# A change to a kernel

A Trainium2 kernel in raw Bass. Each change is traced through the code before it is run; then its result is given, and at the end why.

## The inputs

From the reference program:

~~~python
D_MODEL = 1024
BATCH = 1
SEQ = 512
DEPTH = 2
RMS_EPS = 1e-6
ROPE_THETA = 500000.0
HEAD_DIM = 64
ROPE_DIMS = HEAD_DIM // 4
Q_BLOCK = 128
NEG_INF = -1e30
MLSTM_HEADS = 4
MLSTM_HEAD_DIM = D_MODEL // 2 // MLSTM_HEADS
MLSTM_W = MLSTM_HEADS * MLSTM_HEAD_DIM
MLSTM_CHUNK = 64
CONV_WIDTH = 4
DIFF_HEADS = 4
DIFF_HEAD_DIM = D_MODEL // 2 // DIFF_HEADS // 2
DIFF_W = DIFF_HEADS * 2 * DIFF_HEAD_DIM
NSA_HEADS = D_MODEL // HEAD_DIM
NSA_KV_HEADS = 4
NSA_HEAD_DIM = HEAD_DIM
NSA_Q_W = NSA_HEADS * NSA_HEAD_DIM
NSA_KV_W = NSA_KV_HEADS * NSA_HEAD_DIM
CMP_BLOCK = 32
CMP_STRIDE = 16
CMP_HIDDEN = 256
SEL_BLOCK = 64
N_SEL = 6
N_LOCAL = 2
WINDOW = 256
NSA_Q_BLOCK = 32
FORCE_SCORE = 1e4
FFN_HIDDEN = -(-8 * D_MODEL // (3 * 256)) * 256
EVEN_SPLITS = (2 * MLSTM_W, MLSTM_W, MLSTM_W, MLSTM_HEADS, MLSTM_HEADS, DIFF_W, DIFF_W, DIFF_W)
ODD_SPLITS = (NSA_Q_W,) + (NSA_KV_W,) * 6 + (3 * NSA_HEADS,)
kernel_name = "hybrid_mlstm_diffattn_nsa_swiglu"
~~~

The reference program's inputs, by name, type and shape:

~~~text
x: float32 [1, 512, 1024]
l0_mix_norm: float32 [1024]
l0_w_in: float32 [1024, 3592]
l0_conv_w: float32 [4, 1024]
l0_b_igate: float32 [4]
l0_b_fgate: float32 [4]
l0_mlstm_norm: float32 [4, 128]
l0_lam_q1: float32 [64]
l0_lam_k1: float32 [64]
l0_lam_q2: float32 [64]
l0_lam_k2: float32 [64]
l0_diff_norm: float32 [4, 128]
l0_w_out: float32 [1024, 1024]
l0_ffn_norm: float32 [1024]
l0_w_gate: float32 [1024, 2816]
l0_w_up: float32 [1024, 2816]
l0_w_down: float32 [2816, 1024]
l1_mix_norm: float32 [1024]
l1_w_in: float32 [1024, 2608]
l1_cmp_pos_k: float32 [32, 64]
l1_cmp_w1_k: float32 [2048, 256]
l1_cmp_w2_k: float32 [256, 64]
l1_cmp_pos_v: float32 [32, 64]
l1_cmp_w1_v: float32 [2048, 256]
l1_cmp_w2_v: float32 [256, 64]
l1_b_gate: float32 [16, 3]
l1_w_out: float32 [1024, 1024]
l1_ffn_norm: float32 [1024]
l1_w_gate: float32 [1024, 2816]
l1_w_up: float32 [1024, 2816]
l1_w_down: float32 [2816, 1024]
final_norm: float32 [1024]
~~~

## The kernel

This version passes the check below. Parts that the changes do not touch are left out, as marked.

~~~python
from contextlib import ExitStack
import concourse.bass as bass
from concourse import mybir
ALU = mybir.AluOpType
ACT = mybir.ActivationFunctionType
AX = mybir.AxisListType
F32 = mybir.dt.float32
F32R = mybir.dt.float32r
P = 128
D = 1024
T = 512
KT = D // P
TT = T // P
# ... lines 14 to 20 left out
NCMP, CPAD = 31, 32
# ... lines 22 to 33 left out
def shape_constants():
# ... lines 35 to 51 left out
    n = np.arange(CPAD)
    for i in range(TT):
        seen = (n[None, :] < NCMP) & (16 * n[None, :] + 31 <= i * P + r[:, None])
        c[:, K_CADD + i * CPAD:K_CADD + (i + 1) * CPAD] = np.where(seen, 0.0, -BIG)
        if i == 0:
            c[:, K_VIS:K_VIS + CPAD] = seen
# ... lines 58 to 134 left out
NSETS = TT * 2 * HEADS
# ... lines 136 to 149 left out
BATCHES = NSETS // 8
def batch_tiles(b):
    return set_tiles(*set_of(8 * b)[0:2])
ROUNDS = []
for _b in range(BATCHES):
    _step = 4 if batch_tiles(_b) >= 3 else 8
    ROUNDS += [range(_n, _n + _step) for _n in range(8 * _b, 8 * _b + 8, _step)]
LAST_ROUND = [max(k for k, sets in enumerate(ROUNDS) if sets[0] // 8 == b) for b in range(BATCHES)]
def round_of(n):
    return next(k for k, sets in enumerate(ROUNDS) if n in sets)
def sets_in(k):
    return ROUNDS[k] if 0 <= k < len(ROUNDS) else range(0)
def score_bank(n):
    sets = ROUNDS[round_of(n)]
    r = n - sets[0]
    return r if len(sets) == 4 else r // 4 * 2 + r % 2
def score_column(n):
    sets = ROUNDS[round_of(n)]
    return 256 * ((n - sets[0]) // 2 % 2) if len(sets) == 8 else 0
def scores_seen(n):
    sets = ROUNDS[round_of(n)]
    return n + 1 if len(sets) == 4 else n // 4 * 4 + 4
def maxima_before(n):
    k = round_of(n)
    before = ROUNDS[k - 1]
    return before[0] + len(before) // 2 * (1 + score_bank(n) // 2)
def probs_column(n):
    return 256 * (n // 8 % 2) if batch_tiles(n // 8) <= 2 else 0
VALUE_STEPS = []
for _b in range(BATCHES):
    _w = batch_tiles(_b)
    _first = 2 if _w >= 3 and _b < 7 else _w
    VALUE_STEPS += [(LAST_ROUND[_b] + 2 + (s >= _first), _b, s) for s in range(_w)]
def values_in(k):
    return [(b, s) for at, b, s in VALUE_STEPS if at == k]
def values_end(b):
    return max(at for at, c, _ in VALUE_STEPS if c == b)
def ended_in(k):
    return [b for b in range(BATCHES) if values_end(b) == k]
END_ROUND = values_end(BATCHES - 1) + 1
TAKES = []
for _b in range(BATCHES):
    _count = {1: 4, 2: 2}.get(batch_tiles(_b), 1)
    TAKES += [(_n, _count) for _n in range(8 * _b, 8 * _b + 8, _count)]
TAKE_OF = {first + k: t for t, (first, count) in enumerate(TAKES) for k in range(count)}
# ... lines 195 to 201 stand in the diff
for _k in range(END_ROUND + 1):
    TURNS += [("probs", t) for t in takes_in(_k - 1)] + [("sums", b) for b in ended_in(_k - 1)]
TURN_AT = {turn: p for p, turn in enumerate(TURNS)}
def turn_column(n):
    first, _ = TAKES[TAKE_OF[n]]
    return (n - first) * batch_tiles(n // 8) * P
def gain_at(n, m, it=0):
    c = GAIN[n] + m
    return slice(c, c + 1) if isinstance(it, int) else bass.ds(it * 2 + c, 1)
def tile_at(m, it=0, step=2):
    return slice(m * T, (m + 1) * T) if isinstance(it, int) else bass.ds(it * (step * T) + m * T, T)
def trunk(nc, A, consts, out):
    with ExitStack() as ctx:
        at = [(nc.sbuf_base + 31) // 32 * 32]
        def place(name, width, dt=F32, offset=None):
            o = at[0] if offset is None else offset
            if offset is None:
                at[0] += (4 * width + 31) // 32 * 32
            return nc.alloc_sbuf_tensor_at(name, [P, width], dt, offset=o)[:, :]
        sems = {}
        def S(name):
            if name not in sems:
                sems[name] = ctx.enter_context(nc.semaphore(name))
            return sems[name]
        kc = place("shape_constants", K_END)
        par = place("feature_params", PROWS)
        hT = place("residual", KT * T)
        y_at = at[0]
        yh = place("y_high", KT * T, F32R)
        yl = place("y_low", KT * T, F32R)
        rinv = place("rinv", T)
        raw = [place(f"raw{s}", UNIT) for s in range(RAW)]
        wh = [place(f"w_high{s}", UNIT, F32R) for s in range(SPL)]
        wl = [place(f"w_low{s}", UNIT, F32R) for s in range(SPL)]
        tmp = [place(f"work{s}", 516) for s in range(4)]
        rcol = place("rcol", 4)
        msq = place("msq", 4)
        ssx = place("ssx", 4)
        bif = place("bias_if", 2)
        bgate = place("bias_gate", 48)
        lams = place("lam_sums", 2)
        lame = place("lam_exps", 2)
        neglam = place("neg_lambda", 4)
        w2k = place("w2k", 256)
        w2v = place("w2v", 128)
        ucol = place("u_col", 16)
        densq = place("den_sq", 4)
        em2col = place("exp_neg2m_col", 16)
        hss = place("head_sumsq", 32)
        hrc = place("head_rms", 32)
# ... lines 252 to 258 stand in the diff
        arena = (at[0] + 127) // 128 * 128
        assert arena + 4 * 2 * HT * T <= nc.sbuf_usable_end, (arena + 4 * 2 * HT * T, nc.sbuf_usable_end)
        def row(name, first, rows, dt=F32):
            return place(name, rows * T, dt, arena + 4 * first * T)
        qk = row("qk_m", 0, 8)
        vm = place("v_m", 4 * VMW, F32, arena + 4 * 8 * T)
        so = row("sig_o", 13, 4)
        qd = row("q_d", 17, 4)
        kd = row("k_d", 21, 4)
        vd = row("v_d", 25, 4)
        sn = [row(f"step{s}", 29 + s, 1) for s in range(8)]
        decay = [row("decay0", 13, 3), row("decay1", 29, 3), row("decay2", 25, 4)]
        nmb = row("neg_m_rows", 37, 4)
        pT = [row(f"diff_probs_T{s}", 41 + s, 1) for s in range(2)]
        osb = [place(f"head_rows{s}", P, F32, arena + 4 * (43 * T + s * P)) for s in range(2)]
        osq = place("head_squares", P, F32, arena + 4 * (43 * T + 2 * P))
        mixh = [row("mix_high_m", 4, 4, F32R), row("mix_high_d", 21, 4, F32R)]
        mixl = [row("mix_low_m", 0, 4, F32R), row("mix_low_d", 17, 4, F32R)]
        xnat = row("x_rows", 29, 8)
        grow = row("gate_rows", 29, 8)
        prow = row("param_rows", 37, 1)
        lamv = row("lam_vectors", 38, 1)
        xsq = row("x_squares", 39, 2)
        ipre, fpre = row("i_pre", 41, 1)[0:4, :], row("f_pre", 42, 1)[0:4, :]
        gsum, godd = row("gate_sums", 43, 1)[0:64, :], row("gate_odd", 40, 1)[0:64, :]
        Gh = row("ffn_high", 0, HT, F32R)
        Gl = row("ffn_low", HT, HT, F32R)
        qraw = row("q_raw", 0, 8)
        gpre = row("gate_pre", 31, 1)[0:48, :]
        selm = row("sel_mask", 0, 4)
        tk = row("topk_work", 4, 2)
        qrot = row("q_rot", 8, 8)
        ksd = row("k_sel_dup", 16, 4)
        kwd = row("k_win_dup", 20, 4)
        vsw = row("v_sel_win", 24, 4)
        oacc = row("o_rows", 28, 8)
        kvd = [row("k_cmp_dup", 28, 4), row("v_cmp_dup", 32, 4)]
        kph = row("cmp_in_high", 36, 4, F32R)
        kpl = row("cmp_in_low", 40, 4, F32R)
        sr = [row(f"score{s}", r, 1) for s, r in enumerate((6, 41, 7, 40, 36, 37, 38, 39))]
        eT = [place(f"probs_T{s}", 8 * T, F32, y_at + 4 * 8 * T * s) for s in range(2)]
        osum = [row(f"branch_sums{s}", 42 + s, 1) for s in range(2)]
        vcb = row("vc_blocks", 42, 2)
        vhid = [row(f"v_hidden{s}", 28 + s, 1) for s in range(2)]
        cT = [row(f"cmp_probs_T{i}", 36 + i, 1) for i in range(TT)]
        hrow = row("hidden_rows", 30, 1)
        hg = place("h_gained", KT * T, F32, y_at)
        oh, ol = row("o_high", 8, 8, F32R), row("o_low", 16, 8, F32R)
        orow = place("out_rows", KT * T, F32, y_at + 4 * KT * T)
        abank = [ctx.enter_context(nc.psum_tensor(f"acc{b}", [P, T], F32)) for b in range(ABANKS)]
        aux = ctx.enter_context(nc.psum_tensor("aux", [P, 4, T], F32))
        ident = kc[:, K_IDENT:K_IDENT + P]
        ones = kc[:, K_ONES:K_ONES + P]
        ropec, ropes = kc[:, K_ROPEC:K_ROPEC + T], kc[:, K_ROPES:K_ROPES + T]
        FIN = [[abank[2], abank[3]], [aux[:, 2, :], aux[:, 3, :]], [abank[1], aux[:, 1, :]], [abank[2], abank[3]]]
        SCORE = [aux[:, 0, :], aux[:, 1, :], abank[2][:, :], abank[3][:, :]]
        TURN = [aux[:, 2, :], aux[:, 3, :], abank[1][:, :]]
        TR = abank[2][:, 0:P]
        OUT = [abank[3][:, :], aux[:, 2, :]]
        def num(k):
            return (qk if k < 4 else qd)[:, (k % 4) * T:(k % 4 + 1) * T]
        def step(n):
            return (n // 16, n % 16 // 4, n % 4)
        def decay_of(h, i):
            if h == 3:
                return sn[3] if i == 3 else decay[2][:, block_at(4) + block_at(i):block_at(4) + block_at(i + 1)]
            return decay[h][:, block_at(i):block_at(i + 1)]
        def v_dst(name, i):
            if name == "VD":
                return vd[:, tcol(i)].rearrange("p (h n) -> p h n", n=P)
            return vm[:, i * VMW:(i + 1) * VMW].rearrange("p (h n) -> p h n", n=P + 1)[:, :, 0:P]
        def rows(name):
            return A[name].rearrange("(k p) n -> p k n", p=P)
        w_in0, w_in1 = rows("l0_w_in"), rows("l1_w_in")
        w_out = [rows("l0_w_out"), rows("l1_w_out")]
        w_gate = [rows("l0_w_gate"), rows("l1_w_gate")]
        w_up = [rows("l0_w_up"), rows("l1_w_up")]
        w_down = [rows("l0_w_down"), rows("l1_w_down")]
        w1 = {"C1K": rows("l1_cmp_w1_k"), "C1V": rows("l1_cmp_w1_v")}
        def ps(tile):
            b = BANK[tile][0]
            return abank[b] if b < ABANKS else aux[:, b - ABANKS, :]
        def col(m, n=P):
            return slice(m * n, (m + 1) * n)
        def tcol(m):
            return slice(m * T, (m + 1) * T)
        def bank_free(tile):
# ... lines 346 to 403 left out
        def scores_at(n):
            c, w = score_column(n), batch_tiles(n // 8) * P
            return SCORE[score_bank(n)][:, c:c + w]
        def probs_at(n):
            c, w = probs_column(n), batch_tiles(n // 8) * P
            return sr[n % 8][:, c:c + w]
        def take_probs(eng, t):
            n, count = TAKES[t]
# ... lines 412 to 426 left out
        def _(sp):
# ... lines 428 to 469 left out
            for i in range(1, TT):
# ... lines 471 to 480 left out
            for i in range(TT):
# ... lines 482 to 484 left out
            sp.wait_ge(S("out_done"), 16 * TT)
        @block.tensor
        def _(pe):
# ... lines 488 to 508 left out
            def token_unit(u, tiles, j, fresh=False, behind=None):
                s = u % SPL
                unit_split(u)
                for i, tile in enumerate(tiles):
# ... lines 513 to 521 left out
                    if i == TT - 1:
# ... lines 523 to 525 left out
                    if behind:
                        behind(i)
            def gate_spread(i):
                if i == 0:
                    pe.wait_ge(S("gate_rows"), 7)
                    pe.wait_ge(S("consts_in"), 16)
                    for t in range(TT):
# ... lines 533 to 560 left out
            def norm_columns(n):
                pe.wait_ge(S("sq_sum"), 9 * n)
                for i in range(TT):
# ... lines 564 to 580 left out
            def first_tokens(i):
                tile = ("VD", i)
                wait_bank(pe, tile)
                for k in range(2):
# ... lines 585 to 588 left out
                    if i < TT - 1:
# ... lines 590 to 594 left out
                if i == TT - 1:
# ... lines 596 to 619 left out
            for j in range(4):
                token_unit(AT["VM", j], [("VM", i) for i in range(4)], j, behind=gate_spread if j == 3 else None)
# ... lines 622 to 656 left out
            def values(n):
                m, h, i = step(n)
                if n == 0:
                    for k in range(TT):
                        wait_taken(pe, ("VD", k))
                if n == 16:
                    for k in range(TT):
# ... lines 664 to 767 left out
            def last_tile(u0):
# ... lines 769 to 798 left out
                for i in range(TT):
# ... lines 800 to 866 left out
            def cmp_scores(i):
# ... lines 868 to 872 left out
                for h in range(HEADS):
                    a = slice(64 * (h % 2), 64 * (h % 2) + 64)
                    q = slice((h // 2) * T + i * P, (h // 2) * T + (i + 1) * P)
                    mm = pe.matmul(aux[:, h % 2, (h // 2) * CPAD:(h // 2 + 1) * CPAD], qraw[a, q],
                                   kcd[a, (h // 4) * CPAD:(h // 4 + 1) * CPAD], start=True, stop=True)
# ... lines 878 to 887 left out
            def cmp_sum(i):
                pe.wait_ge(S("c_probsT"), i + 1)
                if i == 0:
                    pe.wait_ge(S("vcb"), 1)
                for g in range(GROUPS):
                    tile = ("OC", 2 * i + g // 2)
                    if g % 2 == 0:
                        wait_bank(pe, tile)
                    mm = pe.matmul(ps(tile)[:, col(g % 2, 256)], cT[i][:, col(g)], vcb[:, col(g, 256)],
                                   start=True, stop=True)
                    if g % 2:
                        mm.then_inc(S("c_sum"), 1)
            def set_scores(n):
# ... lines 901 to 908 left out
                else:
                    pe.wait_ge(S("c_masked"), TT)
# ... lines 911 to 916 left out
            for j in range(4):
                token_unit(FIRST["VSW"] + j, [("VSW", i) for i in range(4)], j)
                if j == 0:
                    hidden_turn("C1V")
                    wait_taken(pe, ("GT", 0))
                    for i in range(TT):
# ... lines 923 to 939 left out
            def wait_turn_bank(turn):
                p = TURN_AT[turn]
                if p < 2:
                    pe.wait_ge(S("c_probsT"), TT)
                elif p == 2:
                    wait_taken(pe, ("OC", 7))
                else:
# ... lines 947 to 949 left out
                    else:
                        pe.wait_ge(S("sums_taken"), k + 1)
            def take_turn(t):
                first, count = TAKES[t]
                wait_turn_bank(("probs", t))
                for n in range(first, first + count):
                    pe.wait_ge(S("s_exp"), n + 1)
                    c, probs = turn_column(n), probs_at(n)
                    for s in range(batch_tiles(n // 8)):
                        mm = pe.transpose(turn_bank(("probs", t))[:, c + s * P:c + (s + 1) * P], probs[:, col(s)], ident)
                    mm.then_inc(S("s_turned"), 1)
            def set_values(b, s):
                i, win, h = set_of(8 * b)
                keys, tiles = set_keys(i, win), set_tiles(i, win)
                if s == 0:
                    for t in range(TAKE_OF[8 * b + 7] - 1, TAKE_OF[8 * b + 7] + 1):
                        wait_probs(pe, t)
                    wait_bank(pe, ("OB", b))
                probs = eT[b % 2].rearrange("p (h t) -> p h t", t=T)
                for g in range(2):
                    v = (keys.start // P + s) * T + 256 * win + (h // 4 + g) * HD
                    mm = pe.matmul(ps(("OB", b))[64 * g:64 * g + 64, :].rearrange("p (h q) -> p h q", q=P),
                                   vsw[:, v:v + HD], probs[:, 4 * g:4 * g + 4, col(s)],
                                   start=(s == 0), stop=(s == tiles - 1))
                if s == tiles - 1:
                    mm.then_inc(S("s_sum"), 1)
            def sums_turn(b):
                wait_taken(pe, ("OB", b))
                wait_turn_bank(("sums", b))
                for a in range(4):
                    mm = pe.transpose(turn_bank(("sums", b))[:, col(a)], osum[b % 2][:, col(a)], ident)
                mm.then_inc(S("sums_turned"), 1)
            def rows_turn(q):
                i, half = TT - 1 - q // 2, q % 2
                pe.wait_ge(S("o_added"), 8 if i >= 2 else 12 if i == 1 else 15 + half)
                if q < 4:
                    pe.wait_ge(S("s_max"), NSETS)
                else:
                    pe.wait_ge(S("mix_low"), MIXED + q - 3)
                for m in range(4):
                    f = i * D + (4 * half + m) * P
                    mm = pe.transpose(SCORE[q % 4][:, col(m)], oacc[:, f:f + P], ident)
                mm.then_inc(S("rows_turned"), 1)
            cmp_sum(0)
# ... lines 994 to 1005 stand in the diff
                    sums_turn(b)
                if k == len(ROUNDS):
                    for q in range(4):
                        rows_turn(q)
                if k == END_ROUND - 1:
                    for q in range(4, 6):
                        rows_turn(q)
                for b, s in values_in(k):
                    set_values(b, s)
            u = FIRST["WO1"]
            unit_split(u)
            wait_bank(pe, ("WO1", 0))
            for first, end in ((P, T), (0, P)):
                pe.wait_ge(S("mix_low"), MIXED + (6 if first else 8))
                for k in range(KT):
                    f = slice(k * T + first, k * T + end)
                    mm = mm3(ps(("WO1", 0))[:, first:end], wh[u % SPL][:, col(k)], wl[u % SPL][:, col(k)],
                             oh[:, f], ol[:, f], k == 0, k == KT - 1)
                    if first and k == 1:
                        sums_turn(BATCHES - 1)
                    if first and k == 2:
                        rows_turn(6)
                    if first and k == 6:
                        rows_turn(7)
            mm.then_inc(S("unit_done"), 1)
            for m in range(1, 8):
                feature_unit(u + m, ("WO1", m), source=(oh, ol))
            ffn(1)
        @block.scalar
        def _(act):
            def norm_y(n, m, it=0):
                act.activation(yh[:, tile_at(m, it)], hT[:, tile_at(m, it)], ACT.Copy,
                               scale=par[:, gain_at(n, m, it)]).then_inc(S("y_high"), 1)
            def square(n, m, it=0):
                if 9 * (n - 1) + m:
                    act.wait_ge(S("sq_sum"), 9 * (n - 1) + m + it * 2)
                act.activation(tmp[1 + m % 2][:, 0:T], hT[:, tile_at(m, it)], ACT.Square).then_inc(S("sq"), 1)
            def norm_rows(n):
# ... lines 1044 to 1064 left out
            def first_y(i):
                wait_taken(act, ("X", 2 * i))
                for m in range(2):
                    f = slice(m * T + i * P, m * T + (i + 1) * P)
                    act.activation(yh[:, f], hT[:, f], ACT.Copy, scale=par[:, gain_at(0, m)])\
                       .then_inc(S("y_tile_high" if i < TT - 1 else "y_high"), 1)
# ... lines 1071 to 1088 left out
            for i in range(TT):
# ... lines 1090 to 1096 left out
            def post(u):
# ... lines 1098 to 1131 left out
                elif name in ("Q", "KS", "KW", "VC"):
                    if (name, j) == ("Q", 3):
                        act.wait_ge(S("hidden_turned"), 1)
                        act.activation(hid.rearrange("p (k g n) -> p k g n", k=2, n=CPAD)[:, :, :, 0:NCMP],
# ... lines 1136 to 1152 left out
                elif name == "VSW":
                    if j == 0:
                        act.wait_ge(S("hidden_turned"), 2)
                        act.wait_ge(S("v_hidden_zero"), 2)
                        for hc in range(2):
                            turned = aux[:, 3, hc * P:hc * P + CCOLS].rearrange("p (g n) -> p g n", n=NCMP)
                            act.activation(vhid[hc].rearrange("p (g h n) -> p g h n", h=4, n=CPAD)[:, :, :, 0:NCMP],
                                           turned.unsqueeze(2).to_broadcast([P, GROUPS, 4, NCMP]), ACT.Copy)\
# ... lines 1161 to 1184 left out
            def cmp_take(i):
                act.wait_ge(S("c_turned"), i + 1)
                act.activation(cT[i], aux[:, 2, :], ACT.Copy).then_inc(S("c_probsT"), 1)
# ... lines 1188 to 1239 left out
            def exponentials(n):
                m, h, i = step(n)
                w = (i + 1) * P
                for j in range(2):
                    s, c = 2 * (n % 4) + j, 2 * (n % 8) + j
                    act.wait_ge(S("d_max"), 2 * n + j + 1)
                    act.activation(sn[s][:, 0:w], sn[s][:, 0:w], ACT.Exp, scale=-1.0, bias=nmx[:, c:c + 1],
                                   accum_out=rsum[:, c:c + 1]).then_inc(S("d_exp"), 1)
# ... lines 1248 to 1311 left out
                    act.activation(so[:, tcol(j)], so[:, tcol(j)], ACT.Sigmoid).then_inc(S("sig_o"), 1)
                if s in (6, 8, 10, 12):
                    h = (s - 6) // 2
                    act.wait_ge(S("o_num"), 4 * h + 4)
                    head_high(4 + h)
                if s >= 17:
                    act.wait_ge(S("head_gated"), s - 16)
                    head_high(s - 17)
                if s >= 2:
                    work(2 * s - 3)
            act.wait_ge(S("o_num"), 31)
            head_high(3, slice(0, 3 * P))
            act.wait_ge(S("o_num"), 32)
            head_high(3, slice(3 * P, T))
            for u in range(FIRST["WO0"], FIRST["UP0"]):
                if u < FIRST["UP0"] - 1:
                    split_high(act, u + SPL)
                post(u)
            ffn(0)
            for u in range(FIRST["KC"], FIRST["WO1"]):
                if u < FIRST["WO1"] - 1:
                    split_high(act, u + SPL)
                post(u)
            def rows_high(q):
                i, half = TT - 1 - q // 2, q % 2
                act.wait_ge(S("rows_turned"), q + 1)
                act.activation(oh.rearrange("p (m t) -> p m t", t=T)[:, 4 * half:4 * half + 4, col(i)],
                               SCORE[q % 4].rearrange("p (m t) -> p m t", t=P), ACT.Copy)\
                   .then_inc(S("mix_high"), 1)
            def take_sums(b):
                if b >= 2:
                    act.wait_ge(S("sums_turned"), b - 1)
                act.wait_ge(S("s_sum"), b + 1)
                act.activation(osum[b % 2], ps(("OB", b))[:, :], ACT.Copy).then_inc(bank_free(("OB", b)), 1)
            def set_exp(n):
                b = n // 8
                act.wait_ge(S("s_max"), n + 1)
                if b >= 2 and n % 8 == 0:
                    act.wait_ge(S("s_coef"), b - 1)
# ... lines 1351 to 1362 stand in the diff
                        take_probs(act, taken.pop(0))
                for t in taken:
                    take_probs(act, t)
                for q in range(4) if k == len(ROUNDS) else range(4, 6) if k == END_ROUND - 1 else ():
                    rows_high(q)
            for q in range(6, 8):
                rows_high(q)
            for u in range(FIRST["WO1"], FIRST["UP1"]):
                if u < FIRST["UP1"] - 1:
                    split_high(act, u + SPL)
                post(u)
            ffn(1)
            for h in range(2):
                tokens = slice(7 * T + 256 * h, 7 * T + 256 * h + 256)
                act.wait_ge(S("half_added"), h + 1)
                if h == 0:
                    act.wait_ge(S("sq_sum"), 27 + 7)
                act.activation(tmp[2][:, 256 * h:256 * h + 256], hT[:, tokens], ACT.Square)\
                   .then_inc(S("half_square"), 1)
                act.activation(hg[:, tokens], hT[:, tokens], ACT.Copy, scale=par[:, gain_at(4, 7)])\
                   .then_inc(S("half_gained"), 1)
                act.wait_ge(S("out_scale"), h + 1)
                for i in (2 * h, 2 * h + 1):
                    act.wait_ge(S("fin_high"), i + 1)
                    act.activation(orow[:, i * D + T:i * D + 2 * T], FIN[i][1][:, :], ACT.Copy,
                                   scale=rcol[:, i:i + 1]).then_inc(S("out_high"), 1)
        @block.vector
        def _(dve):
            def norm_low(n, m, it=0, step=1):
                dve.wait_ge(S("y_high"), 8 * n + m + 1 + it * 2)
                dve.scalar_tensor_tensor(out=yl[:, tile_at(m, it, 2)], in0=hT[:, tile_at(m, it, 2)],
                                         scalar=par[:, gain_at(n, m, it)],
                                         in1=yh[:, tile_at(m, it, 2)].bitcast(F32),
                                         op0=ALU.mult, op1=ALU.subtract).then_inc(S("y_low"), 1)
            def mean_square(n):
                if n == 0:
                    dve.wait_ge(S("x_sq"), TT)
                    src = ssx
                else:
# ... lines 1402 to 1404 left out
            def norm_diag(n):
                dve.wait_ge(S("rcol"), n + 1)
                dve.tensor_tensor(tmp[3][:, 0:T].rearrange("p (i t) -> p i t", t=P),
                                  ident.unsqueeze(1).to_broadcast([P, TT, P]),
                                  rcol.unsqueeze(2).to_broadcast([P, TT, P]), ALU.mult).then_inc(S("norm_diag"), 1)
# ... lines 1410 to 1416 left out
            def first_low(i, m):
                if i < TT - 1:
# ... lines 1419 to 1422 left out
                dve.scalar_tensor_tensor(out=yl[:, f], in0=hT[:, f], scalar=par[:, gain_at(0, m)],
                                         in1=yh[:, f].bitcast(F32), op0=ALU.mult, op1=ALU.subtract)\
                   .then_inc(S("y_tile_low" if i < TT - 1 else "y_low"), 1)
# ... lines 1426 to 1440 left out
            for i in range(1, TT):
# ... lines 1442 to 1498 left out
            def post(u):
# ... lines 1500 to 1523 left out
                elif name == "VSW":
                    if j == 0:
                        dve.wait_ge(S("gates_turned"), 1)
                        dve.tensor_tensor(gates.rearrange("p (i n) -> p i n", n=48),
                                          aux[:, 2, 0:192].rearrange("p (i n) -> p i n", n=48),
                                          bgate.unsqueeze(1).to_broadcast([P, TT, 48]), ALU.add)\
# ... lines 1530 to 1584 left out
                    dve.wait_ge(S("rope_done"), 57)
                    cmp_shift(0)
                elif name == "C1V" and j == 3:
                    wait_unit(dve, u)
                    dve.memset(vcb, 0.0).then_inc(S("vc_zero"), 1)
                    dve.wait_ge(S("rope_done"), 60)
                    cmp_shift(1)
                    cmp_probs(0)
                elif name in ("WO0", "WO1"):
                    wait_unit(dve, u)
                    dve.tensor_tensor(hT[:, tcol(j)], ps((name, j))[:, :], hT[:, tcol(j)], ALU.add)\
                       .then_inc(bank_free((name, j)), 1)
                    norm_low(1 + 2 * int(name[2]), j)
                    if j == 7:
                        split_low(dve, u + SPL)
            def token_take(u, dst):
                name, _ = stage_of(u)
                dve.wait_ge(S("rows_done"), 2)
                for i in (1, 3):
                    if i == 3:
                        wait_unit(dve, u)
                    dve.tensor_scalar(dst[:, tcol(i)], ps((name, i))[:, :], rcol[:, i:i + 1], None, ALU.mult)\
                       .then_inc(bank_free((name, i)), 1)
            def cmp_shift(i):
                x3 = tmp[i % 2][:, 0:T].rearrange("p (h n) -> p h n", n=CPAD)
                dve.wait_ge(S("c_scores"), i + 1)
                if i >= 2:
                    dve.wait_ge(S("c_turned"), i - 1)
                dve.tensor_tensor(tmp[i % 2][:, 0:T].rearrange("p (k a n) -> p a k n", a=2, n=CPAD),
                                  aux[:, 0:2, 0:256].rearrange("p a (k n) -> p a k n", n=CPAD),
                                  kc[:, K_CADD + i * CPAD:K_CADD + (i + 1) * CPAD].unsqueeze(1).unsqueeze(1)
                                  .to_broadcast([P, 2, 8, CPAD]), ALU.add).then_inc(S("c_masked"), 1)
                dve.wait_ge(S("c_masked"), i + 1)
                dve.tensor_reduce(nmx, x3, AX.X, ALU.max).then_inc(S("c_max"), 1)
                dve.wait_ge(S("c_max"), i + 1)
                dve.tensor_tensor(x3, x3, nmx.unsqueeze(2).to_broadcast([P, 16, CPAD]), ALU.subtract)\
                   .then_inc(S("c_shifted"), 1)
            def cmp_probs(i):
                x3 = tmp[i % 2][:, 0:T].rearrange("p (h n) -> p h n", n=CPAD)
# ... lines 1624 to 1636 stand in the diff
                k = slice(c * CCOLS, (c + 1) * CCOLS)
                dve.wait_ge(S("cmp_high"), e + 1)
                dve.scalar_tensor_tensor(out=kpl[:, k].rearrange("p (g n) -> p g n", n=NCMP), in0=cmp_view(v, c),
                                         scalar=par[:, C_POSK + e:C_POSK + e + 1],
                                         in1=kph[:, k].bitcast(F32).rearrange("p (g n) -> p g n", n=NCMP),
                                         op0=ALU.add, op1=ALU.subtract).then_inc(S("cmp_low"), 1)
            def gate_rows():
                g = [grow[0:4, tcol(k)] for k in range(8)]
                s = S("gate_rows")
                dve.memset(g[7], 1.0).then_inc(s, 1)
                dve.wait_ge(S("f_soft"), 3)
                dve.scalar_tensor_tensor(out=g[1], in0=fpre, scalar=0.0, in1=g[0],
                                         op0=ALU.min, op1=ALU.subtract).then_inc(s, 1)
                dve.wait_ge(s, 2)
                dve.tensor_tensor_scan(g[2], g[7], g[1], 0.0, ALU.mult, ALU.add).then_inc(s, 1)
                dve.wait_ge(s, 3)
                dve.wait_ge(S("i_pre"), 1)
                dve.scalar_tensor_tensor(out=g[3], in0=ipre, scalar=bif[0:4, 0:1], in1=g[2],
                                         op0=ALU.add, op1=ALU.subtract).then_inc(s, 1)
                dve.wait_ge(s, 4)
                dve.tensor_tensor_scan(g[4], g[3], g[3], 0.0, ALU.max, ALU.max).then_inc(s, 1)
                dve.wait_ge(s, 5)
                dve.scalar_tensor_tensor(out=g[5], in0=g[2], scalar=-1.0, in1=g[4],
                                         op0=ALU.mult, op1=ALU.subtract).then_inc(s, 1)
                dve.tensor_scalar(g[6], g[4], -1.0, None, ALU.mult).then_inc(s, 1)
            def ffn_post(layer, t, c, it=0):
                n = HT * layer + t
                tile = (f"UP{layer}", 2 * t + c)
                wait_unit(dve, FIRST[f"UP{layer}"] + 2 * t + c, it, 4)
                if c == 0:
                    if t >= 2:
                        dve.wait_ge(S("ffn_prod"), n - 1 + it * 2)
                    take(tmp[2 * (t % 2)][:, 0:T], tile).then_inc(bank_free(tile), 1)
                    if t >= 1:
                        ffn_low(layer, t - 1, it)
                else:
                    take(tmp[2 * (t % 2) + 1][:, 0:T], tile).then_inc(bank_free(tile), 1)
            def ffn_low(layer, t, it=0):
                dve.wait_ge(S("ffn_high"), HT * layer + t + 1 + it * 2)
# ... lines 1676 to 1714 left out
            def head_mean(n):
                m, h, i = step(n)
                dve.wait_ge(S("o_sq"), n + 1)
                if m == 0:
                    r0 = rsum[:, 2 * (n % 8):2 * (n % 8) + 1]
# ... lines 1720 to 1739 left out
            def diff_mix(n):
# ... lines 1741 to 1744 left out
                dve.reciprocal(coef[:, c:c + 1], rsum[:, c + 1:c + 2]).then_inc(s, 1)
                dve.wait_ge(s, 2 * n + 1)
                dve.tensor_scalar(coef[:, c + 1:c + 2], coef[:, c:c + 1], rsum[:, c:c + 1], neglam[:, 0:1],
                                  ALU.mult, ALU.mult).then_inc(s, 1)
                dve.wait_ge(s, 2 * n + 2)
                dve.scalar_tensor_tensor(out=a, in0=b, scalar=coef[:, c + 1:c + 2], in1=a,
# ... lines 1751 to 1853 left out
            def select_step(k):
# ... lines 1855 to 1860 left out
                other = s3.unsqueeze(2).to_broadcast([P, 4, 8, 8])
                own = s3.unsqueeze(3).to_broadcast([P, 4, 8, 8])
                if k:
                    dve.wait_ge(s, k)
                if k == 0:
                    dve.tensor_reduce(ph.rearrange("p (g n) -> p g n", n=CPAD),
                                      tmp[1][:, 0:T].rearrange("p (g h n) -> p g n h", h=4, n=CPAD), AX.X, ALU.add)\
# ... lines 1868 to 1876 left out
                elif k == 4:
                    dve.tensor_tensor(s3, imp.rearrange("p (g j) -> p g j", j=8),
                                      kc[:, K_SA:K_SA + 8].unsqueeze(1).to_broadcast([P, 4, 8]), ALU.mult)\
                       .then_inc(s, 1)
                elif k == 5:
                    dve.tensor_tensor(s3, s3, kc[:, K_SB:K_SB + 8].unsqueeze(1).to_broadcast([P, 4, 8]), ALU.add)\
                       .then_inc(s, 1)
                elif k == 6:
                    dve.tensor_tensor(gt.rearrange("p (g j k) -> p g j k", j=8, k=8), other, own, ALU.is_gt)\
                       .then_inc(s, 1)
                elif k == 7:
                    dve.tensor_tensor(eq.rearrange("p (g j k) -> p g j k", j=8, k=8), other, own, ALU.is_equal)\
                       .then_inc(s, 1)
                elif k == 8:
                    dve.tensor_tensor(eq.rearrange("p (g m) -> p g m", m=64), eq.rearrange("p (g m) -> p g m", m=64),
                                      kc[:, K_KLT:K_KLT + 64].unsqueeze(1).to_broadcast([P, 4, 64]), ALU.mult)\
                       .then_inc(s, 1)
                elif k == 9:
                    dve.tensor_tensor(gt, gt, eq, ALU.add).then_inc(s, 1)
                elif k == 10:
                    dve.tensor_reduce(rank, gt.rearrange("p (b k) -> p b k", k=8), AX.X, ALU.add).then_inc(s, 1)
                else:
                    dve.tensor_scalar(selb, rank, NSEL - 0.5, -BIG, ALU.is_ge, ALU.mult).then_inc(s, 1)
            def cmp_out(i):
                dve.wait_ge(S("gates"), 1)
                for half in range(2):
                    tile = ("OC", 2 * i + half)
                    dve.wait_ge(S("c_sum"), 2 * i + half + 1)
                    g = gate_of(i, half, 0)
                    dve.tensor_tensor(oacc[:, i * D + half * T:i * D + (half + 1) * T].rearrange("p (h d) -> p h d", d=HD),
                                      ps(tile)[:, :].rearrange("p (h d) -> p h d", d=HD),
                                      g.unsqueeze(2).to_broadcast([P, 8, HD]), ALU.mult).then_inc(bank_free(tile), 1)
            def set_max(n):
                i, win, h = set_of(n)
                w = set_tiles(i, win) * P
                if n >= 8:
                    dve.wait_ge(S("s_turned"), n - 7 if probs_column(n) == 0 and n < 80 else n - 15)
                dve.wait_ge(S("s_scores"), scores_seen(n))
                if win:
                    mask = kc[:, K_WIN + 3 * P - w:K_WIN + 3 * P]
                elif i < TT - 1:
                    mask = kc[:, K_CAUSAL + T - w:K_CAUSAL + T]
                else:
                    mask = selm[:, tcol(h // 4)]
                    if h % 4 == 0:
                        dve.wait_ge(S("topk"), 16)
                dve.tensor_tensor_reduce(probs_at(n), scores_at(n), mask, -(HD ** -0.5), BIG,
# ... lines 1924 to 1939 stand in the diff
                    dve.wait_ge(S("o_added"), b - 1)
                dve.tensor_tensor(tmp[b % 2][:, 0:T].rearrange("p (g a d) -> p a g d", g=2, d=HD),
                                  turn_bank(("sums", b)).rearrange("p (a g d) -> p a g d", g=2, d=HD),
                                  coef[:, c:c + 8].rearrange("p (g a) -> p a g", a=4).unsqueeze(3)
                                  .to_broadcast([P, 4, 2, HD]), ALU.mult)\
                   .then_inc(S("sums_taken"), 1)
            def rows_low(q):
                i, half = TT - 1 - q // 2, q % 2
                dve.wait_ge(S("mix_high"), MIXED + q + 1)
                dve.tensor_tensor(ol.rearrange("p (m t) -> p m t", t=T)[:, 4 * half:4 * half + 4, col(i)],
                                  SCORE[q % 4].rearrange("p (m t) -> p m t", t=P),
# ... lines 1951 to 1963 stand in the diff
                        cmp_out(2 * k + r // 2)
                    if r in behind and taken:
# ... lines 1966 to 1971 stand in the diff
                for b in ended_in(k - 1):
                    batch_out(b)
                for q in range(4) if k == len(ROUNDS) else range(4, 6) if k == END_ROUND - 1 else ():
                    rows_low(q)
            for q in range(6, 8):
                rows_low(q)
            for u in range(FIRST["WO1"], FIRST["UP1"]):
                if u < FIRST["UP1"] - 1:
                    split_low(dve, u + SPL)
                post(u)
            ffn(1)
            for h in range(2):
                tokens = slice(256 * h, 256 * h + 256)
                dve.wait_ge(S("half_done"), h + 1)
                dve.tensor_tensor(hT[:, 7 * T + 256 * h:7 * T + 256 * h + 256], ps(("DN1", 7 - h))[:, tokens],
                                  hT[:, 7 * T + 256 * h:7 * T + 256 * h + 256], ALU.add).then_inc(S("half_added"), 1)
                dve.wait_ge(S("half_cols"), h + 1)
                dve.tensor_scalar(msq[:, 2 * h:2 * h + 2],
                                  aux[:, 0, 4 * h:4 * h + 4].rearrange("p (i w) -> p i w", w=2)[:, :, 0],
                                  1.0 / D, EPS, ALU.mult, ALU.add).then_inc(S("msq"), 1)
                dve.wait_ge(S("out_scale"), h + 1)
                for i in (2 * h, 2 * h + 1):
                    dve.wait_ge(S("fin_low"), i + 1)
                    dve.tensor_scalar(orow[:, i * D:i * D + T], FIN[i][0][:, :], rcol[:, i:i + 1], None, ALU.mult)\
                       .then_inc(S("out_low"), 1)
        @block.gpsimd
        def _(pool):
            pool.memset(neghalf, -0.5).then_inc(S("half_ready"), 1)
            pool.wait_ge(S("half_ready"), 1)
            pool.memset(vm.rearrange("p (s n) -> p s n", n=P + 1)[:, :, P:P + 1], 1.0).then_inc(S("ones_in"), 1)
            pool.wait_ge(S("raw_in1"), 16)
            pool.dma_start(bif[0:4, 0:1], A["l0_b_igate"].unsqueeze(1)).then_inc(S("small_in"), 16)
            pool.dma_start(bif[32:36, 1:2], A["l0_b_fgate"].unsqueeze(1)).then_inc(S("small_in"), 16)
            pool.dma_start(bgate, A["l1_b_gate"].rearrange("h b -> (h b)").partition_broadcast(P))\
               .then_inc(S("small_in"), 16)
            for n, name in enumerate(("l0_lam_q1", "l0_lam_k1", "l0_lam_q2", "l0_lam_k2")):
                pool.dma_start(lamv[:, 64 * n:64 * n + 64], A[name].partition_broadcast(P)).then_inc(S("small_in"), 16)
            for hc in range(2):
# ... lines 2010 to 2070 left out
            def decay_cut(h):
# ... lines 2072 to 2074 left out
                for i in range(TT):
# ... lines 2076 to 2105 left out
            def select_masks():
                pool.wait_ge(S("topk"), 12)
                selb = tk[:, 224:256]
                for g in range(4):
                    pool.tensor_tensor(selm[:, tcol(g)].rearrange("p (j t) -> p j t", j=8),
                                       kc[:, K_CAUSAL:K_CAUSAL + T].rearrange("p (j t) -> p j t", j=8),
                                       selb[:, 8 * g:8 * g + 8].unsqueeze(2).to_broadcast([P, 8, 64]), ALU.add)\
                        .then_inc(S("topk"), 1)
            for b in range(NSETS // 8):
# ... lines 2115 to 2117 left out
                pool.wait_ge(S("sums_taken"), b + 1)
# ... lines 2119 to 2152 left out
~~~

## The check

Each version is built for the chip and then run in the instruction-level simulator with its race detector on. The run must end, and the outputs must be finite and agree with the reference within bounds. A version can fail by a data race, a semaphore race, a deadlock, NaN or inf, wrong values, a read of memory that it has not written, or a refusal by the build. The simulator fills memory that was never written with NaN and refuses most reads of bytes that still belong to an earlier tile.

## Change 1, to the kernel above

~~~diff
--- before.py
+++ after.py
@@ -195,7 +195,16 @@
 def takes_in(k):
     return [t for t, (first, _) in enumerate(TAKES) if first in sets_in(k)]
 def on_act(t):
-    return batch_tiles(TAKES[t][0] // 8) >= 2 and t % 2 == 0
+    return t % 2 == (batch_tiles(TAKES[t][0] // 8) == 1)
+def places_of_takes(k, act):
+    sets = sets_in(k)
+    if not sets or k == 1:
+        return ()
+    if len(sets) == 4:
+        return (0, 1) if act else (1, 3)
+    if batch_tiles(sets[0] // 8) == 1:
+        return (5,) if act else (3,)
+    return (3, 6) if act else (7,)
 def taken_before(t):
     return sum(on_act(k) == on_act(t) for k in range(t + 1))
 TURNS = []
@@ -252,7 +261,7 @@
         gates = place("gates", 192)
         nmx = place("neg_max", 16)
         rsum = place("row_sum", 16)
-        coef = place("coef", 16)
+        coef = place("coef", 24)
         kcd = place("kc_dup", 128)
         hid = place("cmp_hidden", 256)
         neghalf = place("neg_half", 32)
@@ -994,12 +1003,11 @@
             set_scores(2)
             set_scores(3)
             cmp_sum(1)
-            cmp_sum(2)
             for k in range(1, END_ROUND):
                 for n in sets_in(k):
-                    if n == 6:
-                        cmp_sum(3)
                     set_scores(n)
+                    if n in (5, 7):
+                        cmp_sum(n // 2)
                 for t in takes_in(k - 1):
                     take_turn(t)
                 for b in ended_in(k - 1):
@@ -1351,12 +1359,12 @@
                 act.activation(probs_at(n), probs_at(n), ACT.Exp, scale=-1.0, bias=nmx[:, n % 16:n % 16 + 1],
                                accum_out=rsum[:, n % 16:n % 16 + 1]).then_inc(S("s_exp"), 1)
             for k in range(END_ROUND + 1):
-                if k == 17:
+                if k == 12:
                     split_high(act, FIRST["WO1"] + 1)
                 for b in ended_in(k - 1):
                     take_sums(b)
                 sets, taken = sets_in(k), [t for t in takes_in(k - 1) if on_act(t)]
-                behind = (0, 1) if len(sets) == 4 else (1, 3)
+                behind = places_of_takes(k, True)
                 for r, n in enumerate(sets):
                     set_exp(n)
                     if r in behind and taken:
@@ -1624,13 +1632,13 @@
                 dve.wait_ge(S("c_exp"), i + 1)
                 dve.tensor_reduce(rsum, x3, AX.X, ALU.add).then_inc(S("c_rsum"), 1)
                 dve.wait_ge(S("c_rsum"), i + 1)
-                dve.reciprocal(coef, rsum).then_inc(S("c_coef"), 1)
+                dve.reciprocal(coef[:, 0:16], rsum).then_inc(S("c_coef"), 1)
                 if i == 0:
                     dve.tensor_tensor(x3, x3, kc[:, K_VIS:K_VIS + CPAD].unsqueeze(1).to_broadcast([P, 16, CPAD]),
                                       ALU.mult).then_inc(S("c_cut"), 1)
                     dve.wait_ge(S("c_cut"), 1)
                 dve.wait_ge(S("c_coef"), i + 1)
-                dve.tensor_tensor(x3, x3, coef.unsqueeze(2).to_broadcast([P, 16, CPAD]), ALU.mult)\
+                dve.tensor_tensor(x3, x3, coef[:, 0:16].unsqueeze(2).to_broadcast([P, 16, CPAD]), ALU.mult)\
                    .then_inc(S("c_probs"), 1)
             def cmp_low(e):
                 v, c = e // CHUNKS, e % CHUNKS
@@ -1924,16 +1932,16 @@
                                          ALU.add, ALU.min, nmx[:, n % 16:n % 16 + 1]).then_inc(S("s_max"), 1)
             def batch_coef(b):
                 i, win, h = set_of(8 * b)
-                c = 8 * (b % 2)
+                c, r = 8 * (b % 3), 8 * (b % 2)
                 dve.wait_ge(S("s_exp"), 8 * b + 8)
-                if b >= 2:
-                    dve.wait_ge(S("sums_taken"), b - 1)
-                dve.reciprocal(coef[:, c:c + 8], rsum[:, c:c + 8]).then_inc(S("s_recip"), 1)
+                if b >= 3:
+                    dve.wait_ge(S("sums_taken"), b - 2)
+                dve.reciprocal(coef[:, c:c + 8], rsum[:, r:r + 8]).then_inc(S("s_recip"), 1)
                 dve.wait_ge(S("s_recip"), b + 1)
                 dve.tensor_tensor(coef[:, c:c + 8], coef[:, c:c + 8], gate_of(i, h // 8, 1 + win), ALU.mult)\
                    .then_inc(S("s_coef"), 1)
             def batch_out(b):
-                c = 8 * (b % 2)
+                c = 8 * (b % 3)
                 dve.wait_ge(S("sums_turned"), b + 1)
                 dve.wait_ge(S("s_coef"), b + 1)
                 if b >= 2:
@@ -1951,13 +1959,10 @@
                                   oh.bitcast(F32).rearrange("p (m t) -> p m t", t=T)[:, 4 * half:4 * half + 4, col(i)],
                                   ALU.subtract).then_inc(S("mix_low"), 1)
             for k in range(END_ROUND + 1):
-                if k == 17:
+                if k == 13:
                     split_low(dve, FIRST["WO1"] + 1)
-                for b in range(BATCHES):
-                    if LAST_ROUND[b] + 2 == k:
-                        batch_coef(b)
                 sets, taken = sets_in(k), [t for t in takes_in(k - 1) if not on_act(t)]
-                behind = (2, 3) if len(sets) == 4 else (4, 7)
+                behind = places_of_takes(k, False)
                 for r, n in enumerate(sets):
                     set_max(n)
                     if k < 2 and r % 2:
@@ -1966,6 +1971,9 @@
                         take_probs(dve, taken.pop(0))
                 for t in taken:
                     take_probs(dve, t)
+                for b in range(BATCHES):
+                    if LAST_ROUND[b] + 1 == k:
+                        batch_coef(b)
                 if 3 <= k < 9:
                     select_step(2 * k - 6)
                     select_step(2 * k - 5)
~~~

### Trace

1. Hunks in order.
 - `on_act` and the new `places_of_takes` change which engine takes a turn and after which set.
 - `coef` grows from 16 to 24 columns, which is 32 bytes per partition.
 - On the tensor queue `cmp_sum(2)` leaves its place before the round loop, and `cmp_sum(3)` moves from before `set_scores(6)`. Both now follow `set_scores(5)` and `set_scores(7)`. This touches OC banks, `cT[2]`, `cT[3]` and `c_sum`.
 - ScalarE: `split_high` moves from k 17 to k 12, and `behind` comes from the new function.
 - `cmp_probs` slices `coef[:, 0:16]`.
 - `batch_coef` and `batch_out` rotate `coef` by three, with `rsum` still by two. The wait becomes `sums_taken >= b - 2`.
 - VectorE: `split_low` moves from k 17 to k 13, and `batch_coef` runs one round earlier, after the takes.

2. Shape of the first rounds. `set_scores(2)`, `set_scores(3)`, the loop from round 1, the old test `if n == 6`, and VectorE's `cmp_out(2 * k + r // 2)` for k < 2 and odd r agree with rounds 0 and 1 holding sets 0–3 and 4–7. Four-set rounds need `batch_tiles(0) >= 3`, so each set of batch 0 is at least 384 columns wide. For set 4, `maxima_before` is 0 + 2·(1 + 0) = 2. For set 6, in score bank 2, it is 4.

3. New tensor order in round 1: scores 4, scores 5, `cmp_sum(2)`, scores 6, scores 7, `cmp_sum(3)`, then turns. Can it hang? VectorE runs `set_max(0)`, `set_max(1)`, `cmp_out(0)`, `set_max(2)`, `set_max(3)`, `cmp_out(1)`, `set_max(4)`, `set_max(5)`, `cmp_out(2)`, `set_max(6)`, `set_max(7)`, `cmp_out(3)`. `cmp_out(2)` waits for `c_sum` of 5 and then 6, which `cmp_sum(2)` gives. That call stands behind scores 5, which by `maxima_before` needs only `s_max` 2. Scores 6 and 7 need `s_max` 4, met by `set_max(3)`. Turn 2 waits for ("OC", 7), freed by `cmp_out(3)`. `places_of_takes` returns `()` for k == 1, so VectorE waits on no turn before that. The order can run, as far as the printed waits show. The BANK table and `wait_bank` are left out.

4. Which bytes do the moved sums read? `cT = [row(f"cmp_probs_T{i}", 36 + i, 1) ...]` places `cT[0..3]` at arena rows 36, 37, 38 and 39. `sr` is built from rows `(6, 41, 7, 40, 36, 37, 38, 39)`, so `sr[4..7]` are those same rows. `probs_at(n)` is `sr[n % 8]`, and `probs_column` is 0 for a batch of three or more tiles. So `set_max(4)` to `set_max(7)` overwrite `cT[0]` to `cT[3]`, one each.

5. Is each overwrite ordered behind its reader?
 - `set_max(4)` writes row 36 after `s_scores` 5. `cmp_sum(0)` stands earlier on the tensor queue, and the Trainium skill's TensorE page says matmuls complete in program order.
 - `set_max(5)` writes row 37 after `s_scores` 6. `cmp_sum(1)` precedes the round loop, so it is ordered in the same way.
 - `set_max(6)` writes row 38. It follows `cmp_out(2)`, whose `dve.wait_ge(S("c_sum"), 2 * i + half + 1)` reaches 6, so the matmuls of `cmp_sum(2)` have finished. The semaphore closes this one.
 - `set_max(7)` writes row 39. Its waits, printed in full, are: `if n >= 8` does not apply; `s_scores >= scores_seen(7)` is 8; and the `topk` wait applies only for h % 4 == 0, while set 7 is the last of its batch.

6. What does `s_scores` 8 prove? The eighth increment belongs to `set_scores(7)`. The new line `if n in (5, 7): cmp_sum(n // 2)` stands after `set_scores(n)`, so the four matmuls of `cmp_sum(3)`, each reading `cT[3][:, col(g)]`, are issued after that increment. VectorE is released while TensorE still reads row 39. The wait for `c_sum` 7 and 8 sits in `cmp_out(3)`, after `set_max(7)` on VectorE. Before the change, `cmp_sum(3)` preceded `set_scores(6)`, so `s_scores` 8 covered it.

7. Could something else order them? `cmp_sum(3)` waits for `c_probsT` 4 (ScalarE's copy, earlier) and for its bank, which holds an earlier OC tile or another occupant. None of these makes VectorE wait for TensorE. A lead of TensorE over VectorE would be timing only. The write covers at least columns 0–383 of row 39, so it meets the operands of g = 0, 1 and 2. This is an unordered write against a read of the same SBUF bytes, open on every schedule.

8. Remaining: `batch_coef(b)` waits for `sums_taken` b - 2, that is `batch_out(b - 3)`. With one-round batches `VALUE_STEPS` ends at LAST + 2, so `batch_out(b - 3)` runs in round LAST[b-3] + 3. `batch_coef(b)` runs in LAST[b-3] + 4, which is later on the same queue. Wide early batches use two rounds each, which leaves more room: batch_out at LAST + 4 against LAST + 7. No cycle.

9. `rsum` reuse: `set_exp(8b)` waits for `s_coef` b - 1, which covers `batch_coef(b - 2)`, the reader of the same eight columns; it now comes earlier. `coef` reuse by three is held by that `sums_taken` wait, raised by the multiply that reads `coef`. `cmp_probs` uses columns 0:16 for 16 sums, so shapes agree, and its use precedes the batches on VectorE.

10. The `coef` growth is 32 bytes, and the arena is rounded to 128; the total cannot be formed from the printed lines. `on_act` affects counts through `taken_before`, which uses the same function. `take_probs` and `wait_probs` are left out, as are the raw-slot waits of the earlier `split_high` and `split_low`.

11. Weighing: the row-39 conflict between `set_max(7)` on VectorE and `cmp_sum(3)` on TensorE has no ordering edge in the printed code, and comes in round 1, before any later doubt. Wrong values could follow from it, but the race detector should report the pair first. The forecast is a data race.

Verdict before the run: it fails with a data race (chance of passing: 4 in 100).

### Result

The version read memory that it had not written, or went out of bounds.

~~~text
RuntimeError: Attempt to read data for sbuf tensor cmp_probs_T3_158 (id: 115) accessed memory that's potentially conflicting with
  - score7_147 (line 229, 
~~~

## Trying a fix

Steps 4 to 6 found this: `cmp_probs_T3` is `cT[3]` and `score7` is `sr[7]`, both on arena row 39. The refused read is `cmp_sum(3)`, after `set_max(7)` has written. `cmp_sum(3)` must precede `set_scores(7)`; the message is cut after "line 229".

~~~diff
--- before.py
+++ after.py
@@ -1007,5 +1007,5 @@
                 for n in sets_in(k):
                     set_scores(n)
-                    if n in (5, 7):
+                    if n in (5, 6):
                         cmp_sum(n // 2)
                 for t in takes_in(k - 1):
~~~

`6 // 2` is still 3, so `cmp_sum(3)` now stands before `set_scores(7)`, and the `s_scores` count of 8 awaited by `set_max(7)` covers its reads. Its bank should need no more than `cmp_out(2)`, which runs after `set_max(5)`, so no cycle appears. No count or space changes. The moved takes, the earlier `batch_coef` and the earlier splits have not yet run to the end; left-out waits there are the remaining risk. Chance of passing: 85 in 100.

The patched version passed the check.

The pass confirms that `cmp_sum(3)` ahead of `set_scores(7)` closes the fault; the patched version was not run on a chip. It cures the ordering itself and keeps `cmp_sum(2)` where the change put it. It gives up one set of the later place for `cmp_sum(3)`: scores 7 now queue behind it. A wait for `c_sum` 8 on VectorE before `set_max(7)` would order the pair too, if the left-out bank waits of `cmp_sum(3)` allow it (not run). The try's bank claim guessed at the left-out BANK table. The try also rests on where `set_scores` raises `s_scores`, which stands in left-out lines; the printed `scores_seen` gives n + 1 for a four-set round, which fits one increment per set.

## Why change 1 failed

The deciding rule is from the code: an increment of `s_scores` covers only the TensorE reads issued before it. Before the change, `cmp_sum(3)` stood ahead of `set_scores(6)`, so the count that `set_max(7)` awaits included its reads.

The Trainium skill's overview calls unsynchronised access to the same memory a real hazard, so a chip could read scores in place of probabilities (not run).

The trace in hindsight. Steps 4 to 7 reached the real pair. Step 11 went wrong: "the race detector should report the pair first". It assumed without checking that an unordered overlap is reported as a race.

The rows that step 4 listed belong to separately named tensors that share bytes. The check states that the simulator refuses most reads of bytes that still belong to an earlier tile, so a refused read was an outcome to weigh beside the race.

Step 8 covered only equal batch widths. A two-round batch that ends at LAST + 3, followed by three one-round batches, would put `batch_coef(b)` and `batch_out(b - 3)` in the same round, the wait first. Which batches are wide is not printed; the patched version keeps those lines and ran clean.

To carry over. When a reader is moved behind the increment that used to cover it, list every tensor placed on its bytes and check that the next writer, under any name, is still ordered after that reader. If the two names differ, consider that the simulator may refuse the read before it reports a race.
